# A change to a kernel

A Trainium2 kernel in raw Bass. Each change is traced through the code before it is run; then its result is given, and at the end why.

## The inputs

From the reference program:

~~~python
D_MODEL = 1024
BATCH = 1
SEQ = 256
DEPTH = 1
MEM_LEN = 256
W_A = D_MODEL
A_CONV = 3
W_B = D_MODEL
B_CONV = 31
X_HEADS = 4
X_HEAD_DIM = D_MODEL // X_HEADS
W_X = X_HEADS * X_HEAD_DIM
N_BRANCH = 3
N_IN = 3 * W_A + 2 * W_B + W_X + N_BRANCH * D_MODEL
SPLITS = [W_A, 2 * W_A, 3 * W_A, 3 * W_A + 2 * W_B, 3 * W_A + 2 * W_B + W_X]
N_GROUPS = 4
EXPERTS_PER_GROUP = 8
N_EXPERTS = N_GROUPS * EXPERTS_PER_GROUP
TOP_K_IN_GROUP = 2
D_FF_EXPERT = D_MODEL // 2
EPS = 1e-6
kernel_name = "hybrid_gated_conv_xattn_hmoe"
_drawn_inputs = setup_inputs
def setup_inputs(seed: int = 0) -> dict:
    key = jax.random.key(seed)
    ks = jax.random.split(key, 26)
    f32 = jnp.float32
    nrm = lambda k, shape, scale: jax.random.normal(k, shape, f32) * scale
    L, D = DEPTH, D_MODEL
    return {
        "x": nrm(ks[0], (BATCH, SEQ, D), 1.0),
        "mem": nrm(ks[1], (BATCH, MEM_LEN, D), 1.0),
        "mix_norm_g": 1.0 + nrm(ks[2], (L, D), 0.02),
        "mem_norm_g": 1.0 + nrm(ks[3], (L, D), 0.02),
        "w_in": nrm(ks[4], (L, D, N_IN), D ** -0.5),
        "b_gate": nrm(ks[5], (L, N_BRANCH * D), 0.02),
        "conv_a_w": nrm(ks[6], (L, A_CONV, W_A), A_CONV ** -0.5),
        "w_out_a": nrm(ks[7], (L, W_A, D), W_A ** -0.5),
        "b_glu": nrm(ks[8], (L, 2 * W_B), 0.02),
        "conv_b_w": nrm(ks[9], (L, B_CONV, W_B), B_CONV ** -0.5),
        "conv_b_b": nrm(ks[10], (L, W_B), 0.02),
        "ln_b_g": 1.0 + nrm(ks[11], (L, W_B), 0.02),
        "ln_b_b": nrm(ks[12], (L, W_B), 0.02),
        "w_out_b": nrm(ks[13], (L, W_B, D), W_B ** -0.5),
        "b_out_b": nrm(ks[14], (L, D), 0.02),
        "w_kv": nrm(ks[15], (L, D, 2 * W_X), D ** -0.5),
        "w_out_x": nrm(ks[16], (L, W_X, D), W_X ** -0.5),
        "w_o": nrm(ks[17], (L, D, D), D ** -0.5),
        "ffn_norm_g": 1.0 + nrm(ks[18], (L, D), 0.02),
        "w_group": nrm(ks[19], (L, D, N_GROUPS), D ** -0.5),
        "b_group": nrm(ks[20], (L, N_GROUPS), 0.01),
        "w_router": nrm(ks[21], (L, D, N_EXPERTS), D ** -0.5),
        "b_router": nrm(ks[22], (L, N_EXPERTS), 0.01),
        "w_gate_up": nrm(ks[23], (L, N_EXPERTS, D, 2 * D_FF_EXPERT), D ** -0.5),
        "w_down": nrm(ks[24], (L, N_EXPERTS, D_FF_EXPERT, D), D_FF_EXPERT ** -0.5),
        "final_norm_g": 1.0 + nrm(ks[25], (D,), 0.02),
    }
def setup_inputs(seed=0):
    import zlib
    import numpy as np
    out = dict(_drawn_inputs(seed))
    spreads = {}
    factors = {'mem_norm_g': 8.0,
     'b_gate': 5.542,
     'b_glu': 2.888,
     'conv_b_b': 2.955,
     'ln_b_g': 28.153,
     'ln_b_b': 24.594,
     'b_out_b': 19.254,
     'b_group': 50.04,
     'b_router': 36.1,
     'final_norm_g': 7.851,
     'ffn_norm_g': 6.869}
    for name, (base, spread) in spreads.items():
        noise = np.random.default_rng([zlib.crc32(name.encode()), seed]).standard_normal(out[name].shape)
        drawn = base * np.exp(spread * noise) if base else spread * noise
        out[name] = jnp.asarray(drawn.astype(out[name].dtype))
    for name, factor in factors.items():
        out[name] = (out[name] * factor).astype(out[name].dtype)
    return out
~~~

## The kernel

This version passes the check below. Parts that the changes do not touch are left out, as marked.

~~~python
import concourse.bass as bass
from concourse import mybir
from contextlib import ExitStack
D = 1024
T = 256
P = 128
KT = D // P
TT = T // P
HEADS = 4
HEAD_DIM = D // HEADS
TAPS_A = 3
TAPS_B = 31
GROUPS = 4
EPG = 8
E = GROUPS * EPG
FF = 512
EPS = 1e-6
SLOTS = 64
MAX_ROUNDS = T // SLOTS
PAIRS = E // 2
TURNS = PAIRS // 2
STEP = 12
# ... lines 23 to 37 left out
for _name, _n in (("ident", P), ("ones", P), ("before", P), ("fold", SLOTS), ("slot_row", P), ("desc_g", GROUPS), ("desc_e", E)):
# ... lines 39 to 52 left out
DENSE = 2 * N_UNITS
# ... lines 54 to 60 left out
r32 = mybir.dt.float32r
# ... lines 62 to 66 left out
def hybrid_moe_kernel(nc, x, mem, w_dense, w_experts, w_route, cols, rows, consts, out):
    ctx = ExitStack()
    with ctx:
        base = (nc.sbuf_base + 63) // 64 * 64
        def at(name, offset, shape, dt=f32):
            return nc.alloc_sbuf_tensor_at(name, [P] + shape, dt, offset=base + offset)
        KB = 1024
        raw = at("raw", 0, [RAW, UNIT])
        hi = at("hi", 96 * KB, [CONV, HALF], r32)
        lo = at("lo", 120 * KB, [CONV, HALF], r32)
        kT = at("kT", 64 * KB, [KT, T])
        v_sb = at("v_sb", 72 * KB, [TT, D])
        qT = at("qT", 80 * KB, [KT, T])
        probsT = at("probsT", 80 * KB, [HEADS, TT, T])
        mem_sb = at("mem_sb", 88 * KB, [TT, D])
        probs = at("probs", 88 * KB, [HEADS, TT, T])
        A0 = 144 * KB
        inA = at("inA", A0, [2, KT, T], r32)
        z_parts = at("z_parts", A0, [3, TT, D], bf16)
        inB = at("inB", A0 + 16 * KB, [2, KT, T], r32)
        ffn_row = at("ffn_row", A0 + 16 * KB, [D])
        route = at("route", A0 + 28 * KB, [768])
        xeT = at("xeT", A0 + 16 * KB, [2, KT, 2, 2 * SLOTS], r32)
        B0 = A0 + 32 * KB
        a_mid = at("a_mid", B0, [KT, T])
        merged = at("merged", B0, [KT, T])
        x2 = at("x2", B0, [TT, D])
        gate = at("gate", B0 + 8 * KB, [KT, T])
        zT = at("zT", B0 + 8 * KB, [KT, T])
        conv = at("conv", B0 + 16 * KB, [KT, T])
        x_again = at("x_again", B0 + 16 * KB, [TT, D])
        lo_last = at("lo_last", B0 + 8 * KB, [HALF], r32)
        hi_last = at("hi_last", B0 + 16 * KB, [HALF], r32)
        u_sb = at("u_sb", B0 + 24 * KB, [KT, T])
        x_sb = at("x_sb", B0 + 24 * KB, [TT, D])
        z_sb = at("z_sb", B0 + 24 * KB, [TT, D])
        hT = at("hT", B0, [4, 2, 2 * SLOTS], r32)
        y_hi = at("y_hi", B0 + 4 * KB, [D], r32)
        y_lo = [at("y_lo0", A0 + 14 * KB, [FF], r32), at("y_lo1", B0 + 30 * KB, [FF], r32)]
        gu_sb = at("gu_sb", B0 + 24 * KB, [2 * FF])
        silu_sb = at("silu_sb", B0 + 28 * KB, [4, 2, SLOTS])
        h_sb = silu_sb
        x3 = at("x3", B0 + 24 * KB, [TT, D])
        S0 = B0 + 32 * KB
        pick2 = at("pick2", S0, [2, TT, 3 * SLOTS], bf16)
        put = at("put", A0 + 12 * KB, [2, T], r32)
        ident_bf = at("ident_bf", S0 + 2 * KB, [P], bf16)
        fold2 = at("fold2", S0 + 2 * KB + 512, [2, SLOTS])
        minus_ident = at("minus_ident", S0 + 4 * KB, [P], r32)
        part = at("part", S0, [2, T])
        square_out = at("square_out", S0, [512])
        ln_mean = at("ln_mean", S0 + 2 * KB, [T])
        ln_rstd = at("ln_rstd", S0 + 3 * KB, [T])
        S1 = S0 + 5 * KB
        cst = at("cst", S1, [N_CST])
        S2 = S1 + (4 * N_CST + 63) // 64 * 64
        col = at("col", S2, [N_COLS])
        S3 = S2 + (4 * N_COLS + 63) // 64 * 64
        route_w = at("route_w", S3, [(KT + 1) * (GROUPS + E)])
        wr = route_w[:, 0:KT * (GROUPS + E)].rearrange("p (k n) -> p k n", n=GROUPS + E)
        br = route_w[:, KT * (GROUPS + E):(KT + 1) * (GROUPS + E)]
        S4 = S3 + (4 * (KT + 1) * (GROUPS + E) + 63) // 64 * 64
        rank_tab = at("rank_tab", S4, [TT, (MAX_ROUNDS + 1) * PAIRS, 3])
        S5 = S4 + 4 * TT * (MAX_ROUNDS + 1) * PAIRS * 3
        comb = at("comb", S5, [TT, E, 4], bf16)
        S6 = S5 + 8 * TT * E
        stat = at("stat", S6, [24])
        comb_slot = at("comb_slot", S6 + 96, [2])
        loops = at("loops", S6 + 128, [2], i32)
        ps = ctx.enter_context(nc.psum_tensor("ps", [P, 8, 512], f32))
        def c_(name):
            return cst[:, CST[name][0]:CST[name][1]]
        ident, ones, before, fold = c_("ident"), c_("ones"), c_("before"), c_("fold")
        def vec(name, c, k=0):
            a = COL[name] + k * KT + c
            return col[:, a:a + 1]
        def sem(name):
            return ctx.enter_context(nc.semaphore(name))
        first_loaded = sem("first_loaded")
        raw_loaded = [sem(f"raw_loaded{s}") for s in range(RAW)]
        hi_made, lo_made, half_used = sem("hi_made"), sem("lo_made"), sem("half_used")
        bank_free = [sem(f"bank_free{b}") for b in range(RING)]
        x_loaded, mem_loaded, cst_loaded, col_loaded = map(sem, ("x_loaded", "mem_loaded", "cst_loaded", "col_loaded"))
        wr_loaded, ffn_loaded, final_loaded, xagain_loaded = map(sem, ("wr_loaded", "ffn_loaded", "final_loaded", "xagain_loaded"))
        sumsq, meansq, root, scaled, xT_turned, x_hi, x_lo = map(sem, ("sumsq", "meansq", "root", "scaled", "xT_turned", "x_hi", "x_lo"))
        memT_turned, mem_hi, mem_lo = map(sem, ("memT_turned", "mem_hi", "mem_lo"))
        glu_value, glu_gate, u_ready = map(sem, ("glu_value", "glu_gate", "u_ready"))
        a_value, a_cv, a_prod, a_hi, a_lo = map(sem, ("a_value", "a_cv", "a_prod", "a_hi", "a_lo"))
        gate_made, merged_a, merged_x, merged_all, merged_hi, merged_lo = map(
            sem, ("gate_made", "merged_a", "merged_x", "merged_all", "merged_hi", "merged_lo"))
        q_made, k_made, v_made = map(sem, ("q_made", "k_made", "v_made"))
        scored, score_max, exps, prob_made, probs_turned, probsT_made, attended, att_hi, att_lo = map(
            sem, ("scored", "score_max", "exps", "prob_made", "probs_turned", "probsT_made", "attended", "att_hi", "att_lo"))
        conv_step, ln_sum, ln_centred, ln_square, ln_sumsq, ln_var, ln_root, ln_scaled, b_silu, b_hi, b_lo = map(
            sem, ("conv_step", "ln_sum", "ln_centred", "ln_square", "ln_sumsq", "ln_var", "ln_root", "ln_scaled", "b_silu", "b_hi", "b_lo"))
        x2_made, z_made, z_part0, z_rest, z_part1, z_part2, zT_turned, zT_made, logits_done = map(
            sem, ("x2_made", "z_made", "z_part0", "z_rest", "z_part1", "z_part2", "zT_turned", "zT_made", "logits_done"))
        route_for_exp, route_exp, member_made, ranked, rank_made = map(
            sem, ("route_for_exp", "route_exp", "member_made", "ranked", "rank_made"))
        loops_made, comb_made = sem("loops_made"), sem("comb_made")
        pick_made, put_made, gathered, xeT_hi, xeT_made = map(sem, ("pick_made", "put_made", "gathered", "xeT_hi", "xeT_made"))
# ... lines 168 to 174 stand in the diff
        ident_made, w_o_done, inverses, pool_chain = map(sem, ("ident_made", "w_o_done", "inverses", "pool_chain"))
        dve_chain, warm_ready, warm_used = map(sem, ("dve_chain", "warm_ready", "warm_used"))
        ln_mean_made, ln_rstd_made, conv_summed, squares_summed = map(
            sem, ("ln_mean_made", "ln_rstd_made", "conv_summed", "squares_summed"))
        X2_BANK = (6, 0, 1, 0)
        LOGIT_BANK = (7, 6)
        Y = [ps[:, b, :] for b in range(4)]
        G0, G1 = ps[:, 4, :], ps[:, 5, :]
        DN = [ps[:, 6, :], ps[:, 7, :]]
        def sums(t):
            return ps[:, 2 * t:2 * t + 2, :].rearrange("p a b -> p (a b)")
        def raw_slot(u):
            return (u + 2) % RAW_DENSE, u // RAW_DENSE
        RAW_BASE = [0] * RAW
        for u in range(N_UNITS):
            RAW_BASE[raw_slot(u)[0]] += 1
        def expert_slot(m):
            return (m + 4) % RAW
        def raw_flat(slot, h):
            return raw[:, slot, h * HALF:(h + 1) * HALF]
        def raw_half(slot, h):
            return raw_flat(slot, h).rearrange("p (a b) -> p a b", b=T)
        def conv_half(buf, N):
            return buf[:, N % CONV, :].rearrange("p (a b) -> p a b", b=T)
# ... lines 199 to 213 left out
        def gathered_view():
            return ps[:, 6:8, :].rearrange("p a (c x s) -> p (a c) x s", x=2, s=SLOTS)
# ... lines 216 to 301 left out
        def _(act):
            def make_hi(N, slot, loaded, h):
# ... lines 304 to 307 left out
                if N >= CONV:
                    act.wait_ge(half_used, N - (CONV - 1))
                return nc.scalar.activation(conv_half(hi, N), raw_half(slot, h), ACT.Copy)
# ... lines 311 to 328 left out
            for c in range(KT):
                act.wait_ge(xT_turned, c // 2 + 1)
                nc.scalar.activation(inA[:, 0, c, :], ps[:, 4 + c // 2, (c % 2) * T:(c % 2 + 1) * T], ACT.Copy,
# ... lines 332 to 342 left out
            def mem_parts(pair_):
                for c in (2 * pair_, 2 * pair_ + 1):
                    act.wait_ge(memT_turned, pair_ + 1)
                    nc.scalar.activation(inB[:, 0, c, :], ps[:, 6 + pair_ % 2, (c % 2) * T:(c % 2 + 1) * T],
                                         ACT.Copy, scale=vec("mem_g", c)).then_inc(mem_hi, 1)
# ... lines 348 to 354 left out
            def turned_probs(h):
                act.wait_ge(probs_turned, h + 1)
                nc.scalar.activation(probsT[:, h, :, :].rearrange("p a b -> p (a b)"), ps[:, 6 + h % 2, :],
                                     ACT.Copy).then_inc(probsT_made, 1)
            def attention_hi(h):
                act.wait_ge(attended, h + 1)
                nc.scalar.activation(inB[:, 0, 2 * h:2 * h + 2, :].rearrange("p a b -> p (a b)"),
                                     ps[:, 6 + h % 2, :], ACT.Copy).then_inc(att_hi, 1)
# ... lines 363 to 375 left out
            def branch_b_hi():
                act.wait_ge(b_silu, KT)
                act.dma_start(x_again[:, :, :], x.rearrange("(t p) d -> p t d", p=P)).then_inc(xagain_loaded, 16)
                act.wait_ge(half_used, FIRST["out_x"] + 4)
                nc.scalar.activation(inB[:, 0, :, :], u_sb[:, :, :], ACT.Copy).then_inc(b_hi, 1)
            def expert_xeT(i, par):
                act.wait_ge(gathered, i + 1)
                nc.scalar.activation(xeT[:, par, :, :, 0:SLOTS], gathered_view(), ACT.Copy).then_inc(xeT_hi, 1)
# ... lines 384 to 388 left out
            def x2_turned(c2):
                act.wait_ge(zT_turned, c2 + 1)
                for k in range(2):
                    nc.scalar.activation(zT[:, 2 * c2 + k, :], ps[:, X2_BANK[c2], k * T:(k + 1) * T], ACT.Copy,
                                         scale=vec("ffn_g", 2 * c2 + k)).then_inc(zT_made, 1)
            def load_ffn_row():
                act.wait_ge(half_used, FIRST["w_o"])
# ... lines 396 to 409 left out
            for n in range(DENSE):
# ... lines 411 to 413 left out
                if name in ("glu_value", "glu_gate", "gate0", "gate1", "gate2", "a_value", "q", "k"):
                    act.wait_ge(half_used, n + 1)
                if name in ("glu_value", "glu_gate"):
                    dst = u_sb if name == "glu_value" else gate
                    fn = ACT.Identity if name == "glu_value" else ACT.Sigmoid
                    for k in range(2):
                        last = nc.scalar.activation(dst[:, 2 * q4 + k, :], bank[:, k * T:(k + 1) * T], fn,
                                                    bias=vec("b_glu", 2 * q4 + k, int(name == "glu_gate")))
                    last.then_inc(bank_free[b], 1)
                    act.wait_ge(bank_free[b], n // RING + 1)
                    act.sem_inc(glu_value if name == "glu_value" else glu_gate, 1)
                elif name in ("gate0", "gate1", "gate2"):
# ... lines 426 to 431 left out
                    for k in range(2):
                        last = nc.scalar.activation(gate[:, 2 * q4 + k, :], bank[:, k * T:(k + 1) * T], ACT.Sigmoid,
                                                    bias=vec("b_gate", 2 * q4 + k, int(name[-1])))
                    last.then_inc(bank_free[b], 1)
                    act.wait_ge(bank_free[b], n // RING + 1)
                    act.sem_inc(gate_made, 1)
                elif name in ("a_value", "q", "k"):
                    dst, made = {"a_value": (a_mid, a_value), "q": (qT, q_made), "k": (kT, k_made)}[name]
                    nc.scalar.activation(dst[:, two, :].rearrange("p a b -> p (a b)"), bank, ACT.Copy).then_inc(made, 1)
                    act.wait_ge(made, q4 + 1)
                    act.sem_inc(bank_free[b], 1)
                elif name == "a_b":
                    act.wait_ge(a_prod, q4 + 1)
                    nc.scalar.activation(inB[:, 0, two, :], gate[:, two, :], ACT.Copy).then_inc(a_hi, 1)
                elif name == "v" and n % 2 == 1:
                    act.wait_ge(half_used, n + 1)
                    g = q4 // 2
                    for t in range(TT):
                        nc.scalar.activation(v_sb[:, t, 512 * g:512 * g + 512], ps[:, (n - 1 + t) % RING, :],
                                             ACT.Copy).then_inc(bank_free[(n - 1 + t) % RING], 1)
# ... lines 452 to 454 left out
                elif name == "out_b":
                    act.wait_ge(merged_all, q4 + 1)
                    nc.scalar.activation(inA[:, 0, two, :], merged[:, two, :], ACT.Copy).then_inc(merged_hi, 1)
# ... lines 458 to 461 left out
            def expert_hi(j, at_half, k):
                m, N0 = (at_half + k) // 2, DENSE + at_half + k
                slot = expert_slot(m)
                act.wait_ge(raw_loaded[slot], 32 * j + 16 * (RAW_BASE[slot] + 1 + m // RAW))
                act.wait_ge(half_used, 2 * STEP * j + (N0 - CONV))
                nc.scalar.activation(expert_half(hi, N0), raw_flat(slot, k % 2), ACT.Copy).then_inc(hi_made, 1)
            x2_square(1, 0)
            act.wait_ge(warm_used, 1)
            nc.scalar.activation(stat[:, 23:24], stat[:, 23:24], ACT.Sqrt).then_inc(warm_used, 1)
            x2_square(1, 1)
            x2_turned(2)
            act.wait_ge(meansq, 3)
            nc.scalar.activation(stat[:, 6:8], stat[:, 4:6], ACT.Sqrt).then_inc(root, 1)
            x2_turned(3)
            for t in range(TT):
                act.wait_ge(z_made, t + 1)
                nc.scalar.activation(z_parts[:, 0, t, :], z_sb[:, t, :], ACT.Copy).then_inc(z_part0, 1)
            act.wait_ge(route_for_exp, 1)
            nc.scalar.activation(R["g_exp"], R["g_exp"], ACT.Exp).then_inc(route_exp, 1)
            act.wait_ge(z_rest, 1)
            nc.scalar.activation(z_parts[:, 1, 0, :], z_sb[:, 0, :], ACT.Copy).then_inc(z_part1, 1)
            dense_hi(DENSE + 2)
            act.wait_ge(z_rest, 2)
            nc.scalar.activation(z_parts[:, 1, 1, :], z_sb[:, 1, :], ACT.Copy).then_inc(z_part1, 1)
            act.wait_ge(route_for_exp, 2)
            nc.scalar.activation(R["diff"], R["diff"], ACT.Exp).then_inc(route_exp, 1)
            act.wait_ge(x2_made, 4)
            expert_hi(0, 0, 3)
# ... lines 490 to 498 stand in the diff
                    nc.scalar.activation(y_lo[g][:, :], DN[g], ACT.Copy).then_inc(y_lo_made, 1)
            def y_out(used):
                act.wait_ge(half_used, used)
                nc.scalar.activation(y_hi[:, :], ps[:, 6:8, :].rearrange("p a b -> p (a b)"), ACT.Copy).then_inc(y_hi_made, 1)
            def hT_hi(count):
                act.wait_ge(h_made, count)
                nc.scalar.activation(hT[:, :, :, 0:SLOTS], h_sb[:, :, :, :], ACT.Copy).then_inc(h_hi, 1)
            def step(j, r):
                start = isinstance(j, int) and j == 0 and r == 0
                i = 2 * j + r
                at_half = 0 if start else STEP * r - 4
                used = 2 * STEP * j + (DENSE + at_half)
                def more(*halves):
                    for k in halves:
                        expert_hi(j, at_half, k)
# ... lines 514 to 549 stand in the diff
                if not start:
                    more(11)
                act.wait_ge(gate_folded, i + 1)
                if not start:
                    act.wait_ge(h_lo, i)
                nc.scalar.activation(silu_sb[:, :, :, :].rearrange("p f x s -> p (f x s)"), G0, ACT.Silu).then_inc(silu_made, 1)
                if not start:
                    more(12, 13)
            step(0, 0)
            step(0, 1)
            act.wait_ge(loops_made, 1)
            last_turn = nc.scalar.value_load(loops[0:1, 0:1], min_val=TURNS - 1, max_val=MAX_ROUNDS * TURNS - 1)
            with act.Fori(1, last_turn + 1) as j:
                step(j, 0)
                step(j, 1)
            act.wait_ge(half_used, 2 * STEP * last_turn + (DENSE + 2 * STEP - 4))
            hT_hi(2 * last_turn + 2)
            y_out(2 * STEP * last_turn + (DENSE + 2 * STEP - 4))
            expert_hi(last_turn, 2 * STEP - 4, 2)
            y_out_lo(2 * last_turn + 1)
            expert_hi(last_turn, 2 * STEP - 4, 3)
            act.wait_ge(half_used, 2 * STEP * last_turn + (DENSE + 2 * STEP))
            for g in range(2):
                nc.scalar.activation(y_hi[:, g * 512:(g + 1) * 512], (G0, G1)[g], ACT.Copy).then_inc(last_hi, 1)
# ... lines 574 to 582 left out
        def _(dve):
# ... lines 584 to 714 left out
            for n in range(DENSE):
# ... lines 716 to 720 left out
                if name in ("a_c", "a_b", "out_a", "out_x", "out_b"):
                    dve.wait_ge(half_used, n + 1)
# ... lines 723 to 760 left out
                elif name == "w_o" and n % 2 == 1:
# ... lines 762 to 764 left out
                    for t in range(TT):
                        if t == 0:
                            dve.wait_ge(w_o_done, g + 1)
                        else:
                            dense_lo(n + 2)
                            dve.wait_ge(half_used, n + 1)
# ... lines 771 to 788 left out
            def expert_lo(j, at_half, k):
                m, N0 = (at_half + k) // 2, DENSE + at_half + k
# ... lines 791 to 844 left out
            def xeT_lo(i, par):
                dve.wait_ge(xeT_hi, i + 1)
                nc.vector.tensor_tensor(xeT[:, par, :, :, SLOTS:2 * SLOTS], gathered_view(),
                                        xeT[:, par, :, :, 0:SLOTS].bitcast(f32), ALU.subtract).then_inc(xeT_made, 1)
            def make_pick(par, q):
                slots = c_("slot_row")[:, 0:SLOTS].rearrange("p (t x s) -> p t x s", t=1, x=1).to_broadcast([P, TT, 3, SLOTS])
                of_slot = rank_tab[:, :, q, :].rearrange("p t o (x c) -> p t (o x) c", c=1).to_broadcast([P, TT, 3, SLOTS])
                nc.vector.tensor_tensor(pick2[:, par, :, :].rearrange("p t (x s) -> p t x s", s=SLOTS), slots, of_slot, ALU.is_equal).then_inc(pick_made, 1)
# ... lines 853 to 860 left out
            rank4 = rank.rearrange("p t (e x) -> p t e x", x=3)
            for x, of in enumerate((member[:, :, 0:PAIRS], member[:, :, PAIRS:E], member[:, :, 0:PAIRS])):
                ins = nc.vector.scalar_tensor_tensor(rank4[:, :, :, x], rk, 1.0, of, ALU.add, ALU.mult)
            link(ins)
            nc.vector.tensor_scalar(rank_tab[:, :, 0:PAIRS, :], rank4, -1.0, None, ALU.add).then_inc(rank_made, 1)
            dve.wait_ge(rank_made, 1)
            make_pick(0, slice(0, 1))
            make_pick(1, slice(1, 2))
            expert_lo(0, 0, 2)
            xeT_lo(0, 0)
            expert_lo(0, 0, 3)
            for r in range(1, MAX_ROUNDS + 1):
                ins = nc.vector.tensor_scalar(rank_tab[:, :, r * PAIRS:(r + 1) * PAIRS, :], rank4, -1.0 - float(SLOTS * r), None,
                                              ALU.add)
            link(ins)
            link(nc.vector.tensor_reduce(stat[:, 12:13], ps[:, 5, 2 * PAIRS:3 * PAIRS], AX.X, ALU.max))
            link(nc.vector.tensor_scalar(stat[:, 13:14], stat[:, 12:13], float(SLOTS), float(TURNS), ALU.is_gt, ALU.mult))
            for r in range(2, MAX_ROUNDS):
                link(nc.vector.tensor_scalar(stat[:, 14:15], stat[:, 12:13], float(SLOTS * r), float(TURNS), ALU.is_gt, ALU.mult))
                link(nc.vector.tensor_tensor(stat[:, 13:14], stat[:, 13:14], stat[:, 14:15], ALU.add))
            nc.vector.tensor_scalar(loops[:, 0:1], stat[:, 13:14], float(TURNS - 1), None, ALU.add).then_inc(loops_made, 1)
            def hT_lo(count):
                dve.wait_ge(h_made, count)
                dve.wait_ge(h_hi, count)
                nc.vector.tensor_tensor(hT[:, :, :, SLOTS:2 * SLOTS], h_sb[:, :, :, :], hT[:, :, :, 0:SLOTS].bitcast(f32),
                                        ALU.subtract).then_inc(h_lo, 1)
            def slot_weights(i, par):
                dve.wait_ge(slotted, i + 1)
                parts = G0[:, 0:8].rearrange("p (x k) -> p x k", x=2)
                nc.vector.tensor_tensor(fold2[:, :, :],
                                        fold.rearrange("p (o s) -> p o s", o=1).to_broadcast([P, 2, SLOTS]),
                                        parts[:, :, 3:4].to_broadcast([P, 2, SLOTS]), ALU.mult).then_inc(fold2_made, 1)
                nc.vector.tensor_reduce(comb_slot[:, par:par + 1], parts[:, :, 0:3], AX.XY, ALU.add).then_inc(comb_slot_made, 1)
            def y_out_lo(g, bank, done):
                nc.vector.tensor_tensor(y_lo[g][:, :], bank, y_hi[:, g * 512:(g + 1) * 512].bitcast(f32),
                                        ALU.subtract).then_inc(done, 1)
            def step(j, r):
                first = isinstance(j, int)
                i = 2 * j + r
                start = first and i == 0
                at_half = 0 if start else STEP * r - 4
                def more(*halves):
                    for k in halves:
                        expert_lo(j, at_half, k)
# ... lines 905 to 917 stand in the diff
                    more(10, 11, 12)
                dve.wait_ge(silu_made, i + 1)
                dve.wait_ge(up_folded, i + 1)
                if not start:
                    dve.wait_ge(h_lo, i)
                up = G1[:, 0:4 * SLOTS].rearrange("p (f o s) -> p f o s", o=1, s=SLOTS).to_broadcast([P, 4, 2, SLOTS])
                nc.vector.tensor_tensor(h_sb[:, :, :, :], silu_sb[:, :, :, :], up, ALU.mult).then_inc(h_made, 1)
                if not start:
                    more(13)
            step(0, 0)
            step(0, 1)
            dve.wait_ge(loops_made, 1)
            last_turn = nc.vector.value_load(loops[0:1, 0:1], min_val=TURNS - 1, max_val=MAX_ROUNDS * TURNS - 1)
            with dve.Fori(1, last_turn + 1) as j:
                step(j, 0)
                step(j, 1)
            hT_lo(2 * last_turn + 2)
            expert_lo(last_turn, 2 * STEP - 4, 2)
            expert_lo(last_turn, 2 * STEP - 4, 3)
            dve.wait_ge(half_used, 2 * STEP * last_turn + (DENSE + 2 * STEP))
            for g in range(2):
                dve.wait_ge(last_hi, g + 1)
                y_out_lo(g, (G0, G1)[g], last_lo)
# ... lines 941 to 947 left out
        def _(pe):
            mm = nc.tensor.matmul
            pe.wait_ge(cst_loaded, 16)
            def turn(dst_bank, src, done):
                for k in range(2):
                    for t in range(TT):
                        last = nc.tensor.transpose(ps[:, dst_bank, k * T + t * P:k * T + (t + 1) * P], src(t, k), ident)
                last.then_inc(done, 1)
# ... lines 956 to 963 left out
            def columns(N, acts, arriving=False):
                w_hi, w_lo = conv_half(hi, N), conv_half(lo, N)
                for c in range(2):
                    dst = ps[:, N % RING, c * T:(c + 1) * T]
                    for k in range(KT):
                        if arriving and c == 0:
                            pe.wait_ge(x_lo, k + 1)
                        mm(dst, w_hi[:, k, c * P:(c + 1) * P], acts[:, 0, k, :], start=(k == 0), stop=False)
                        mm(dst, w_hi[:, k, c * P:(c + 1) * P], acts[:, 1, k, :], start=False, stop=False)
                        last = mm(dst, w_lo[:, k, c * P:(c + 1) * P], acts[:, 0, k, :], start=False, stop=(k == KT - 1))
                last.then_inc(half_used, 1)
            def contraction(N, acts, tile_done=None, between=lambda: None):
# ... lines 976 to 978 left out
                for t in range(TT):
                    dst = ps[:, (N - h + t) % RING, :]
                    for k in range(4):
                        tok = slice(t * P, (t + 1) * P)
                        first, end = h == 0 and k == 0, h == 1 and k == 3
                        mm(dst, acts[:, 0, 4 * h + k, tok], w_hi[:, k, :], start=first, stop=False, skip_group_check=True)
                        mm(dst, acts[:, 1, 4 * h + k, tok], w_hi[:, k, :], start=False, stop=False, skip_group_check=True)
                        last = mm(dst, acts[:, 0, 4 * h + k, tok], w_lo[:, k, :], start=False, stop=end, skip_group_check=True)
                    if tile_done and h == 1 and t == 0:
                        last.then_inc(tile_done, 1)
                    if t == 0:
                        between()
                last.then_inc(half_used, 1)
# ... lines 992 to 999 left out
            def scores(h):
# ... lines 1001 to 1006 left out
                for t in range(TT):
                    for c in range(2):
                        last = mm(ps[:, 6 + h % 2, t * T:(t + 1) * T], qT[:, 2 * h + c, t * P:(t + 1) * P],
                                  kT[:, 2 * h + c, :], start=(c == 0), stop=(c == 1))
                last.then_inc(scored, 1)
            def turn_probs(h):
# ... lines 1013 to 1017 left out
                for m in range(TT):
                    for t in range(TT):
                        last = nc.tensor.transpose(ps[:, 6 + h % 2, m * T + t * P:m * T + (t + 1) * P],
                                                   probs[:, h, t, m * P:(m + 1) * P], ident)
                last.then_inc(probs_turned, 1)
            def attend(h):
# ... lines 1024 to 1027 left out
                for c in range(2):
                    for m in range(TT):
                        last = mm(ps[:, 6 + h % 2, c * T:(c + 1) * T],
                                  v_sb[:, m, (2 * h + c) * P:(2 * h + c + 1) * P], probsT[:, h, m, :],
                                  start=(m == 0), stop=(m == TT - 1))
                last.then_inc(attended, 1)
# ... lines 1034 to 1037 left out
            def channel_sum(bank, tile_sum, ready, done):
                pe.wait_ge(ready, 1)
                mm(ps[:, bank, 0:T], ones, tile_sum, start=True, stop=True).then_inc(done, 1)
            def logits(g):
# ... lines 1042 to 1045 left out
                for c in range(4 * g, 4 * g + 4):
                    pe.wait_ge(zT_made, c + 1)
                    for t in range(TT):
                        last = mm(ps[:, LOGIT_BANK[t], 0:GROUPS + E], zT[:, c, t * P:(t + 1) * P], wr[:, c, :],
                                  start=(c == 0), stop=(c == KT - 1), skip_group_check=True)
                if g == 1:
                    last.then_inc(logits_done, 1)
# ... lines 1053 to 1088 left out
            def seed(b):
                g = b % 2
                mm(Y[b], ident, x2[:, b // 2, g * 512:(g + 1) * 512], start=True, stop=False,
                   skip_group_check=True)
# ... lines 1093 to 1096 left out
            mm(ps[:, 5, 0:PAIRS], before, either[:, 0, :], start=True, stop=True)
            mm(ps[:, 5, PAIRS:2 * PAIRS], ones, either[:, 0, :], start=True, stop=False)
            mm(ps[:, 5, PAIRS:2 * PAIRS], before, either[:, 1, :], start=False, stop=True)
            mm(ps[:, 5, 2 * PAIRS:3 * PAIRS], ones, either[:, 0, :], start=True, stop=False)
            mm(ps[:, 5, 2 * PAIRS:3 * PAIRS], ones, either[:, 1, :], start=False, stop=True).then_inc(ranked, 1)
            def gather(i, par, tiles=range(KT)):
                pe.wait_ge(pick_made, i + 1)
                for c in tiles:
                    dst = ps[:, 6 + c // 4, c % 4 * 2 * SLOTS:(c % 4 + 1) * 2 * SLOTS]
                    for k in range(3 * TT):
                        part_, t = k // TT, k % TT
                        if isinstance(i, int) and i == 0 and c == 0:
                            pe.wait_ge((z_part0, z_part1, z_part2)[part_], t + 1)
                        last = mm(dst, z_parts[:, part_, t, c * P:(c + 1) * P],
                                  pick2[:, par, t, 0:2 * SLOTS],
                                  start=(k == 0 and c % 4 == 0), stop=(k == 3 * TT - 1), skip_group_check=True)
                if c == KT - 1:
                    last.then_inc(gathered, 1)
            def gate_or_up(j, at_half, k, par):
                N = DENSE + at_half + k
                pe.wait_ge(lo_made, 2 * STEP * j + (N + 1))
                dst = G0 if k < 4 else G1
                for kt in range(4):
                    for w in (hi, lo):
                        last = mm(dst, xeT[:, par, 4 * (k % 2) + kt, k // 2 % 2, :], expert_half(w, N)[:, kt * 512:(kt + 1) * 512],
                                  start=(k % 4 == 0 and kt == 0 and w is hi),
                                  stop=(k % 4 == 3 and kt == 3 and w is lo), skip_group_check=True)
                last.then_inc(half_used, 1)
            def down(j, at_half, k, x, DN=DN):
                N = DENSE + at_half + k
                h = k % 2
                pe.wait_ge(lo_made, 2 * STEP * j + (N + 1))
                for kt in range(2):
                    for w in (hi, lo):
                        for g in range(2):
                            a = kt * D + g * 512
                            last = mm(DN[g], hT[:, 2 * h + kt, x, :], expert_half(w, N)[:, a:a + 512],
                                      start=(x == 0 and h == 0 and kt == 0 and w is hi),
                                      stop=(x == 1 and h == 1 and kt == 1 and w is lo), skip_group_check=True)
                last.then_inc(half_used, 1)
            def combine(par, tiles=range(TT)):
                for t in tiles:
                    for g in range(2):
                        for y in (y_hi[:, g * 512:(g + 1) * 512], y_lo[g][:, :]):
                            last = mm(Y[2 * t + g], put[:, par, t * P:(t + 1) * P], y,
                                      start=False, stop=False, skip_group_check=True)
                    last.then_inc(combined, 1)
            def y_remainder(count):
                pe.wait_ge(y_hi_made, count)
                for g in range(2):
# ... lines 1147 to 1159 stand in the diff
            def step(j, r, q):
                first = isinstance(j, int)
                i = 2 * j + r
                start = first and i == 0
                at_half = 0 if start else STEP * r - 4
                pe.wait_ge(xeT_made, i + 1)
                if not start:
# ... lines 1167 to 1190 stand in the diff
                for t in range(TT):
                    if start and t == 0:
                        pe.wait_ge(comb_made, 1)
                        pe.wait_ge(ident_made, 1)
                    for x in range(2):
                        mm(G0[:, 0:8], picked(t, x),
                           comb[:, t, :, :].rearrange("p (x q) k -> p x q k", x=2)[:, :, q, :].rearrange("p x o k -> p x (o k)"),
                           start=(t == 0 and x == 0), stop=(t == TT - 1 and x == 1), skip_group_check=True)
                for t in range(TT):
                    for x in range(2):
                        last = mm(G0[:, T + t * P:T + (t + 1) * P], picked(t, x), ident_bf[:, :],
# ... lines 1202 to 1210 stand in the diff
                pe.wait_ge(put_made, i + 1)
                for f in range(FF // P):
                    last = mm(G0[:, f * 2 * SLOTS:(f + 1) * 2 * SLOTS], gu_sb[:, f * P:(f + 1) * P],
                              fold2[:, :, :].rearrange("p x s -> p (x s)"), start=True, stop=True, skip_group_check=True)
                last.then_inc(gate_folded, 1)
                if not start:
                    pe.wait_ge(xeT_made, i + 2)
                    pe.wait_ge(h_lo, i)
                    down(j, at_half, 8, 0)
                    down(j, at_half, 9, 0)
                pe.wait_ge(up_out, i + 1)
                for f in range(FF // P):
                    last = mm(G1[:, f * SLOTS:(f + 1) * SLOTS], gu_sb[:, FF + f * P:FF + (f + 1) * P], fold,
                              start=True, stop=True, skip_group_check=True)
                last.then_inc(up_folded, 1)
                if not start:
                    down(j, at_half, 10, 1)
                    down(j, at_half, 11, 1)
            step(0, 0, slice(0, 1))
            step(0, 1, slice(1, 2))
            last_turn = nc.tensor.value_load(loops[0:1, 0:1], min_val=TURNS - 1, max_val=MAX_ROUNDS * TURNS - 1)
            with pe.Fori(1, last_turn + 1) as j:
                step(j, 0, bass.ds(j % TURNS * 2, 1))
                step(j, 1, bass.ds(j % TURNS * 2 + 1, 1))
# ... lines 1235 to 1238 left out
            down(last_turn, 2 * STEP - 4, 0, 0, (G0, G1))
            down(last_turn, 2 * STEP - 4, 1, 0, (G0, G1))
            down(last_turn, 2 * STEP - 4, 2, 1, (G0, G1))
            pe.wait_ge(put_made, 2 * last_turn + 1)
            pe.wait_ge(y_lo_made, 4 * last_turn + 2)
            combine(0)
            down(last_turn, 2 * STEP - 4, 3, 1, (G0, G1))
            pe.wait_ge(put_made, 2 * last_turn + 2)
            pe.wait_ge(last_lo, 2)
            combine(1)
def kernel(x, mem, mix_norm_g, mem_norm_g, w_in, b_gate, conv_a_w, w_out_a, b_glu,
# ... lines 1250 to 1262 left out
    put_const("fold", np.concatenate([np.eye(SLOTS), np.eye(SLOTS)]))
    put_const("slot_row", np.arange(P) % SLOTS)
# ... lines 1265 to 1294 left out
~~~

## The check

Each version is built for the chip and then run in the instruction-level simulator with its race detector on. The run must end, and the outputs must be finite and agree with the reference within bounds. A version can fail by a data race, a semaphore race, a deadlock, NaN or inf, wrong values, a read of memory that it has not written, or a refusal by the build. The simulator fills memory that was never written with NaN and refuses most reads of bytes that still belong to an earlier tile. The race detector takes semaphore waits and drains, with what follows from them, as order. Queue order serves between TensorE's matmuls and transposes, except in the row-tile case below; on another engine it does not order a compute instruction's write after an earlier compute instruction's read, whatever the distance. It also counts as data races, when nothing orders them, two engines on one PSUM bank and 32-partition quadrant, reads included; two matmuls from different row tiles of one tiling mode into one bank and quadrant; and two Pool instructions in which different Q7 cores both read or both write the same 16 partitions, the cores being counted from each operand's start partition. A wait on an engine's compute instruction covers its earlier compute instructions. Most reads of SBUF or PSUM bytes last written under another tensor's name are refused, padding included.

## Change 1, to the kernel above

~~~diff
--- before.py
+++ after.py
@@ -168,7 +168,7 @@
         gate_out, up_out, slotted, comb_slot_made = map(sem, ("gate_out", "up_out", "slotted", "comb_slot_made"))
         fold2_made, gate_folded, up_folded = map(sem, ("fold2_made", "gate_folded", "up_folded"))
         silu_made, h_made, h_hi, h_lo = map(sem, ("silu_made", "h_made", "h_hi", "h_lo"))
-        xeT_rest, y_rest = sem("xeT_rest"), sem("y_rest")
+        y_rest = sem("y_rest")
         y_hi_made, y_lo_made, combined = map(sem, ("y_hi_made", "y_lo_made", "combined"))
         sumsq3, out_made, stored = map(sem, ("sumsq3", "out_made", "stored"))
         last_hi, last_lo = sem("last_hi"), sem("last_lo")
@@ -490,9 +490,6 @@
             nc.scalar.activation(ident_bf[:, :], ident, ACT.Copy).then_inc(ident_made, 1)
             nc.scalar.activation(minus_ident[:, :], ident, ACT.Copy, scale=-1.0).then_inc(ident_made, 1)
             expert_xeT(0, 0)
-            def expert_xeT_lo(i, par):
-                act.wait_ge(xeT_rest, i)
-                nc.scalar.activation(xeT[:, par, :, :, SLOTS:2 * SLOTS], gathered_view(), ACT.Copy).then_inc(xeT_made, 1)
             def y_out_lo(count):
                 act.wait_ge(y_rest, count)
                 for g in range(2):
@@ -514,36 +511,34 @@
                 if start:
                     more(4, 5, 6)
                 else:
-                    more(2)
+                    more(2, 3)
                     if not isinstance(j, int):
                         y_out(used)
-                    more(3, 4)
+                    more(4)
+                    if not isinstance(j, int):
+                        y_out_lo(i - 1)
+                    more(5, 6)
                     act.wait_ge(half_used, used)
                     hT_hi(i)
-                    more(5, 6)
-                    if not isinstance(j, int):
-                        y_out_lo(i - 1)
+                more(7)
                 act.wait_ge(half_used, used + 4)
                 if not start:
                     act.wait_ge(gate_folded, i)
                 nc.scalar.activation(gu_sb[:, 0:FF], G0, ACT.Copy).then_inc(gate_out, 1)
                 if start:
-                    more(7)
                     act.wait_ge(comb_made, 1)
                     act.wait_ge(loops_made, 1)
                 else:
-                    more(7, 8)
+                    more(8)
                 expert_xeT(i + 1, (r + 1) % 2)
-                act.wait_ge(comb_slot_made, i + 1)
                 act.wait_ge(slotted, i + 1)
                 nc.scalar.activation(put[:, r, :], G0[:, T:2 * T], ACT.Copy).then_inc(put_made, 1)
                 if start:
-                    more(8)
-                more(9)
-                expert_xeT_lo(i + 1, (r + 1) % 2)
-                if not start:
-                    more(10)
+                    more(8, 9)
+                else:
+                    more(9, 10)
                 act.wait_ge(half_used, used + 8)
+                act.wait_ge(comb_slot_made, i + 1)
                 if not start:
                     act.wait_ge(up_folded, i)
                 nc.scalar.activation(gu_sb[:, FF:2 * FF], G1, ACT.Copy, scale=comb_slot[:, r:r + 1]).then_inc(up_out, 1)
@@ -905,13 +900,14 @@
                 if start:
                     more(4, 5, 6, 7)
                 else:
-                    more(2)
-                    more(3, 4)
-                    hT_lo(i)
-                    more(5, 6, 7, 8)
+                    more(2, 3)
+                    more(4, 5, 6, 7, 8)
+                xeT_lo(i + 1, (r + 1) % 2)
                 slot_weights(i, r)
                 if start:
                     more(8)
+                else:
+                    hT_lo(i)
                 more(9)
                 make_pick(r, slice(r + 2, r + 3) if first else bass.ds(2 * j + (r + 2), 1))
                 if not start:
@@ -1147,13 +1143,6 @@
                     last = mm(DN[g], minus_ident[:, :], y_hi[:, g * 512:(g + 1) * 512], start=False, stop=True,
                               skip_group_check=True)
                 last.then_inc(y_rest, 1)
-            def xeT_remainder(i, par):
-                pe.wait_ge(xeT_hi, i + 1)
-                for a in range(2):
-                    last = mm(DN[a], minus_ident[:, :],
-                              xeT[:, par, 4 * a:4 * a + 4, :, 0:SLOTS].rearrange("p c x s -> p (c x) s"),
-                              start=False, stop=True, skip_group_check=True)
-                last.then_inc(xeT_rest, 1)
             seed(2)
             gather(0, 0)
             seed(3)
@@ -1167,24 +1156,24 @@
                     pe.wait_ge(silu_made, i)
                 gate_or_up(j, at_half, 0, r)
                 gate_or_up(j, at_half, 1, r)
-                gate_or_up(j, at_half, 2, r)
                 if not first:
                     y_remainder(i - 1)
-                gate_or_up(j, at_half, 3, r)
+                gate_or_up(j, at_half, 2, r)
                 if not first:
                     pe.wait_ge(put_made, i - 1)
                     pe.wait_ge(y_lo_made, 2 * i - 2)
                     combine(r, (0,))
+                gate_or_up(j, at_half, 3, r)
+                if not first:
+                    combine(r, (1,))
+                gather(i + 1, (r + 1) % 2, (0, 1, 2, 3))
                 if not start:
                     pe.wait_ge(h_made, i)
                 else:
                     pe.wait_ge(loops_made, 1)
                 gate_or_up(j, at_half, 4, r)
-                if not first:
-                    combine(r, (1,))
-                gather(i + 1, (r + 1) % 2, (0, 1, 2))
+                gather(i + 1, (r + 1) % 2, (4, 5, 6, 7))
                 gate_or_up(j, at_half, 5, r)
-                gather(i + 1, (r + 1) % 2, (3, 4, 5, 6, 7))
                 pe.wait_ge(gate_out, i + 1)
                 def picked(t, x):
                     return pick2[:, r, t, x * SLOTS:(x + 2) * SLOTS]
@@ -1202,9 +1191,6 @@
                                   start=(x == 0), stop=(x == 1), skip_group_check=True)
                 last.then_inc(slotted, 1)
                 gate_or_up(j, at_half, 6, r)
-                if start:
-                    pe.wait_ge(ident_made, 2)
-                xeT_remainder(i + 1, (r + 1) % 2)
                 gate_or_up(j, at_half, 7, r)
                 pe.wait_ge(fold2_made, i + 1)
                 pe.wait_ge(comb_slot_made, i + 1)
~~~

### Trace

1. The diff, hunk by hunk.
 - Semaphores: `xeT_rest` goes, `y_rest` stays.
 - ACT: `expert_xeT_lo`, which read banks 6 and 7, wrote the low half of `xeT` and incremented `xeT_made`, goes.
 - ACT `step`: `y_out`, `y_out_lo`, `hT_hi` and `more(...)` are reordered. `act.wait_ge(comb_slot_made, i + 1)` moves from before the `put` copy to before the `up_out` copy.
 - DVE `step`: `xeT_lo(i + 1, (r + 1) % 2)` is added before `slot_weights`, and `hT_lo` moves after it.
 - PE: `xeT_remainder` goes, with its waits on `xeT_hi` and, at the start, `ident_made` 2.
 - PE `step`: `y_remainder`, both `combine` parts and both `gather` parts move, the gather now split 4 and 4.

2. Buffer depth for `more`. `expert_hi` waits for `half_used` at N0 - CONV. `hi` spans 96 to 120 KiB, which is three halves of 8 KiB, so CONV is 3. The dense form waits for N - 2. The one-lower expert count fits a fourth buffer, `hi_last`/`lo_last`; the body of `expert_half` is left out. So `more(k)` needs `half_used` at used + k - 3.

3. Can the new PE order deadlock? Take a loop step with i = 2.
 - Gates 0 and 1 give used+2. `y_remainder(1)` needs `y_hi_made` 1. ACT reaches `y_out(used)` after `more(2, 3)`, whose largest need is used+0, so this is met.
 - `y_rest` then reaches 1. ACT passes `more(4)` (used+1), and `y_out_lo(1)` gives `y_lo_made` 2, which PE wants as 2i-2 = 2.
 - Gate 2 gives used+3 before that wait, and gate 3 gives used+4. `gather(3)` wants `pick_made` 4. Two picks come from the prologue and one each from steps 0 and 1, which makes 4.
 - `more(7)` wants used+4, which gate 3 supplies with no help from `gate_out`. The `h_made` 2 that `hT_hi(2)` wants is produced in step 1.
 - Gates 4 and 5 give used+6, `gate_out` 3 follows, then `more(8)` (used+5) and `expert_xeT(3)`, which needs `gathered` 4; the gather ended before gate 5.
 No cycle appears.

4. The rest of the same step. DVE does `more(4..8)`, then `xeT_lo(3)` on `xeT_hi` 4, then `slot_weights` on `slotted` 3. PE issues `slotted` after `gate_out` and does not need `xeT_made` 4 until before `down` 8. ACT `more(9, 10)` needs used+6 and used+7, both before the PE fold waits. The copy into `up_out` needs used+8, which gate 7 gives, and `comb_slot_made` from DVE. DVE gets there without `up_out`. No deadlock here.

5. Start step, i = 0. ACT `more(4, 5, 6)` and `more(7)` need at most DENSE+4, and gates 0 to 3 give it. PE waits for `loops_made` before gate 4, and DVE increments it before its `step(0, 0)`. ACT `more(8, 9)` needs DENSE+6, given by gate 5. This also closes. After the loop, with last turn L, `y_lo_made` has 2 from each of 2L loop steps plus 2 from the epilogue, equal to the `4 * last_turn + 2` wanted.

6. Banks 6 and 7. Does `gather(i+1)` overwrite live data? `y_lo_made` 2i-2 covers the ACT drain of y before the gather. In steps 0 and 1 the wait `pe.wait_ge(xeT_made, i + 1)` covers the DVE read of the previous gather, and through `xeT_hi` the ACT read. `down` at 8 waits for `xeT_made` i+2 before writing banks 6 and 7. ACT reads these banks in `expert_xeT` and DVE reads them only after `xeT_hi` i+2, so the two readers are ordered.

7. Operands of the added `xeT_lo`: one PSUM input, one SBUF input, SBUF output. VectorE may take at most one tensor input from PSUM, by the Trainium skill's PSUM page, and this takes one. The high half it subtracts is written by `expert_xeT`, the increment it waits on. The old contents of `xeT[:, par]` were last read by the gates of step i-1; ACT has waited for used+4 before its copy, and DVE inherits that. `xeT_made` still rises once per step.

8. `hT_lo(i)` moved later: `down` still waits for `h_lo` i, and ACT waits for `h_lo` i before the Silu overwrites `silu_sb`, which is `h_sb`. The low half of `hT` is written after `h_hi`, itself after `half_used` used. The dropped `ident_made` 2 matters only for `minus_ident`, next read in `y_remainder` at i = 2, long after `gate_out` 1 from a later ACT instruction.

9. The moved `comb_slot_made` wait. What did it order at its old place? PE writes both results into G0, bank 4: columns 0 to 7 for the weights and T to 2T-1 for `put`, then increments `slotted`. Readers:
 - DVE `slot_weights`: `dve.wait_ge(slotted, i + 1)`, then `parts = G0[:, 0:8]...` read by a `tensor_tensor` and a `tensor_reduce`.
 - ACT: `act.wait_ge(slotted, i + 1)`, then `nc.scalar.activation(put[:, r, :], G0[:, T:2 * T], ...)`.
 Before the change, ACT waited for `comb_slot_made` i+1, incremented by the second DVE read, so ACT read bank 4 after DVE. Now both start on `slotted` alone.

10. Is there another line that orders the pair? Before its reads DVE waits for `hi_made` (as far as printed), `xeT_hi` i+2 and `slotted` i+1. `expert_xeT` precedes the `put` copy on ACT, and `more(8)` precedes that too. DVE never waits for `put_made` or for hi of half 9 before `slot_weights`; `more(9)` comes after it on both engines. On ACT, nothing between `expert_xeT` and `put` waits on DVE work later than the previous step; the `comb_slot_made` wait comes after `more(9)`. PE joins both with `fold2_made`, `comb_slot_made` and `put_made`, but only for its own following write.

11. Concrete trip, i = 0: `slotted` becomes 1. ACT copies G0 columns 256 to 511 while DVE reads columns 0 to 7, all 128 partitions, bank 4. Disjoint columns do not help: the skill's PSUM page says ScalarE and VectorE reads in one bank and quadrant collide, and colliding reads return wrong data. The same pair recurs in step 1 and every loop step.

12. Weighing. Waits, counts, `xeT` handling and banks 6 and 7 all close. The `put` copy and `slot_weights` are left unordered on bank 4 in every step, first in step 0, on every schedule. No deadlock or build fault was found ahead of it. The forecast is that the race detector will report a PSUM bank conflict between ACT and DVE on G0.

Verdict before the run: it fails with a data race (chance of passing: 4 in 100).

### Result

The version failed with a data race.

~~~text
PsumBankConflict: PSUM bank conflict (core 0): Activation READ(ps) and the earlier DVE READ(ps) both use PSUM bank 4, partitions 0-31, and nothing orders them: the earlier instruction is DVE instruction #505 and engine Activation is only synchronized with DVE instructions through #500.
Prior Instruction I-2388 : DVE TensorReduce out=[dt.float32@comb_slot_98_set:[[2, 128], [1, 1]]] in=[dt.float32@ps_set+2048:[[4096, 128], [4, 2], [1, 3]]] op=AluOpType.add axis=AxisListType.XY  update:S[comb_slot_made]++1
Current Instruction I-1021 : ACT Activation wait:S[slotted]>=1 out=[dt.float32r@put_84_set:[[512, 128], [1, 256]]] in=[dt.float32@ps_set+2304:[[4096, 128], [1, 256]], 0, 1, 0] func=ActivationFunctionType.Copy  update:S[put_made]++1
~~~

## Trying a fix

Step 9 found this fault. Prior I-2388 is the DVE `tensor_reduce` in `slot_weights`, which increments `comb_slot_made`; current I-1021 is the ACT `put` copy, waiting only on `slotted`. Both read bank 4. The moved `comb_slot_made` wait must again precede that copy.

~~~diff
--- before.py
+++ after.py
@@ -532,4 +532,5 @@
                     more(8)
                 expert_xeT(i + 1, (r + 1) % 2)
+                act.wait_ge(comb_slot_made, i + 1)
                 act.wait_ge(slotted, i + 1)
                 nc.scalar.activation(put[:, r, :], G0[:, T:2 * T], ACT.Copy).then_inc(put_made, 1)
@@ -539,5 +540,4 @@
                     more(9, 10)
                 act.wait_ge(half_used, used + 8)
-                act.wait_ge(comb_slot_made, i + 1)
                 if not start:
                     act.wait_ge(up_folded, i)
~~~

The `comb_slot_made` increment follows both DVE reads of G0, so the `put` copy comes after them, and the later scale read stays covered. A cycle is the new risk: DVE first needs `xeT_hi` i+2, `slotted` i+1 and high halves through 8, or 7 at the start. ACT supplies its part earlier, and PE needs no `put_made` i+1 before `slotted`. A hidden fault elsewhere in the reordering remains possible, but a pass is likely. Chance of passing: 90 in 100.

The patched version passed the check.

The pass confirms that the restored `comb_slot_made` wait closes the conflict without a deadlock; the patched version was not run on a chip. It cures the fault, giving up the wait's later place and the overlap of these reads. "must again precede" is too strong: ordering the `put` copy before both DVE reads would serve too.

## Why change 1 failed

Two engines on one PSUM bank and quadrant conflict when nothing orders them, reads and disjoint columns included; the rule comes from the check and from the Trainium skill's PSUM page. Before the change the ACT copy came after both DVE reads, because ACT had waited for the increment on the second one.

A chip would be harmed when the reads overlap: the page measures ScalarE and VectorE reads colliding, with error 1004 and wrong data. No chip run of this kernel is shown.

The trace in hindsight. Steps 9 to 11 decided it: the moved wait, the missing substitute, and the first trip. Step 10 has false clauses. The first is "`more(8)` precedes that too". At the start step, the one that failed, `more(8, 9)` stands after the `put` copy; `more(8)` precedes it only in the later steps. The second is that nothing between `expert_xeT` and `put` on ACT waits on DVE work later than the previous step: PE raises `slotted` after gate 5, which waits in `gate_or_up` for `lo_made` of half 5, made by DVE in the same step. The finding is untouched, since `expert_hi` waits for no DVE increment directly and the `lo_made` of half 5 comes before both reads of `slot_weights` on DVE. The message settles that no other path orders the pair. The closures on deadlock, banks 6 and 7 and `xeT` agree with the pass of the patched version, which moves one wait and leaves the rest of the reordering as it was. Step 2's fourth buffer rested on the left-out `expert_half`.

To carry over. When a wait is moved later past a PSUM read, list what it ordered at its old place, including another engine's accesses to the same bank and quadrant, at disjoint columns too. Two readers released by one semaphore are not ordered with each other by it.
